# A change to a kernel

A Trainium2 kernel in raw Bass. Each change is traced through the code before it is run; then its result is given, and at the end why.

## The inputs

From the reference program:

~~~python
D_MODEL = 1024
BATCH = 1
SEQ = 128
DEPTH = 2
DEC_BATCH = 1
DEC_SEQ = 256
PAST_LEN = 128
GRID_W = 64
N_MIXERS = 2
N_HYENA_LAYERS = (DEPTH + 1) // 2
N_ATTN_LAYERS = DEPTH // 2
SHORT_CONV = 3
FILTER_HIDDEN = 64
N_BANDS = 16
POS_EMB_DIM = 1 + 2 * N_BANDS
DECAY_TARGET = 1e-2
FAST_DECAY_PCT = 0.3
SLOW_DECAY_PCT = 1.5
N_HEADS = 16
HEAD_DIM = D_MODEL // N_HEADS
WIN_ROWS = 8
WIN_COLS = 16
Q_BLOCK = 128
N_GROUPS = 4
EXPERTS_PER_GROUP = 4
N_EXPERTS = N_GROUPS * EXPERTS_PER_GROUP
TOP_K = 2
D_EXPERT = 512
DEEPNORM_ALPHA = (2 * DEPTH) ** 0.25
DEEPNORM_BETA = (8 * DEPTH) ** -0.25
LN_EPS = 1e-5
kernel_name = 'hybrid_hyena_natten_hmoe_diffusion_step'
~~~

The reference program's inputs, by name, type and shape:

~~~text
x_prompt: float32 [1, 128, 1024]
x_sample: float32 [1, 256, 1024]
cache_k: float32 [1, 1, 16, 128, 64]
cache_v: float32 [1, 1, 16, 128, 64]
c: float32 [1, 1024]
c_ctx: float32 [1024]
w_ada: float32 [2, 1024, 6144]
b_ada: float32 [2, 6144]
ln_g: float32 [2, 2, 1024]
ln_b: float32 [2, 2, 1024]
hy_w_in: float32 [1, 1024, 3072]
hy_b_in: float32 [1, 3072]
hy_conv_w: float32 [1, 3, 3072]
hy_conv_b: float32 [1, 3072]
hy_f_w1: float32 [1, 33, 64]
hy_f_b1: float32 [1, 64]
hy_f_w2: float32 [1, 64, 64]
hy_f_b2: float32 [1, 64]
hy_f_w3: float32 [1, 64, 2048]
hy_f_freq: float32 [1, 64]
hy_decay: float32 [1, 2048]
hy_d: float32 [1, 1024]
hy_w_out: float32 [1, 1024, 1024]
hy_b_out: float32 [1, 1024]
na_w_qkv: float32 [1, 1024, 3072]
na_b_qkv: float32 [1, 3072]
na_rpb: float32 [1, 16, 15, 31]
na_w_out: float32 [1, 1024, 1024]
na_b_out: float32 [1, 1024]
moe_w_group: float32 [2, 1024, 4]
moe_b_group: float32 [2, 4]
moe_w_expert: float32 [2, 1024, 16]
moe_b_expert: float32 [2, 16]
moe_w_up: float32 [2, 16, 1024, 1024]
moe_w_down: float32 [2, 16, 512, 1024]
~~~

## The kernel

This version passes the check below. Parts that the changes do not touch are left out, as marked.

~~~python
import itertools
import math
from contextlib import ExitStack
import numpy as np
import concourse.bass as bass
from concourse import mybir
D = 1024
KT = D // 128
PROMPT, SAMPLE = 128, 256
TOK = PROMPT + SAMPLE
TT = TOK // 128
COND = [0, 1, 1]
# ... lines 13 to 27 left out
TOKENS_AT = [slice(1, 1 + PROMPT), *(slice(PROMPT + 2 + k, PROMPT + 2 + k + 255, 2) for k in range(2))]
NEG = -1.0e30
RING = 6
EXTRA = 5
ADA_W, IN_W, OUT_W, QKV_W = 12, 6, 2, 6
MOE_W = 3 * EXPERTS
COND_SEG = [("cond0", 0, 0), ("cond1", 0, 1), ("cond2", 0, 2), ("cond3", 0, 3), ("cond4", 0, 11),
            ("cond5", 1, 0), ("cond6", 1, 1), ("cond7", 1, 2), ("cond8", 1, 3)]
DOTS = [[4, 5, 6, 7, 8, 9, 10], [4, 5, 6, 7, 8, 9, 10, 11]]
# ... lines 37 to 44 stand in the diff
def place_weights():
    free, held, last, loads = list(range(RING)), [], {}, {}
    for name in LOAD_ORDER:
        n = PIECES.get(name, 1)
        W_AT[name] = len(W_SLOT)
        if name.startswith("moe"):
            turn = free + [RING + 1, RING + 2, RING, RING + 3, RING + 4]
# ... lines 52 to 67 left out
def ending(l):
    return [(f"out{l}_00", 1), (f"out{l}_01", 1), (f"out{l}_10", 1), (f"xf{l}_0", 2), (f"out{l}_11", 1), (f"logit{l}_0", 1), (f"tok{l}_0", 2),
            (f"out{l}_20", 1), (f"xf{l}_1", 2), (f"out{l}_21", 1), (f"logit{l}_1", 1), (f"tok{l}_1", 2),
            (f"gf{l}", 1), (f"xf{l}_2", 2), (f"logit{l}_2", 1), (f"tok{l}_2", 2), (f"rank{l}", 1)]
G_AT = {}
_at = 0
for _name, _n in [("mlp0", 1), ("decay0", 1), ("decay1", 1), ("mlp1", 1), ("decay2", 1), ("decay3", 1),
                  ("cond0", 1), ("filt0", 4), ("cond0_sum", 1), ("cond1", 1), ("filt1", 4), ("cond1_sum", 1),
                  ("cond2", 1), ("filt2", 4), ("cond2_sum", 1), ("cond3", 1), ("cond3_sum", 1), ("xm0", 8),
                  *[p for s in range(IN_W) for p in ((f"in_{s}", 4), *([(f"filtK{q}", 4) for q in range(3)] if s == 0 else []))
                    if s < 5],
# ... lines 79 to 93 stand in the diff
V_ADA, V_CC, V_CS, V_BQK = 0, 96, 104, 112
V_BIN, V_CW, V_CB = 128, 152, 224
V_LNG, V_LNB = 248, 280
V_COLS = 312
MLP_W1, MLP_W2, MLP_COL = TOK, TOK + FH, TOK + 3 * FH
MLP_COLS = MLP_COL + 3
DFT_COLS = 2048
# ... lines 101 to 111 left out
def shape_constants():
# ... lines 113 to 125 left out
    for L in (PROMPT, SAMPLE):
        pos = np.arange(L, dtype=np.float32)[by_parity if L == SAMPLE else slice(None), None]
# ... lines 128 to 147 left out
def side_by_side(A, feat, cols):
    vectors = np.concatenate([A[n].reshape(-1, 128) for n in ("b_ada", "c_ctx", "c")]
                             + [A["na_b_qkv"][0, 0:2 * D].reshape(-1, 128)]
                             + [A[n].reshape(-1, 128) for n in ("hy_b_in", "hy_conv_w", "hy_conv_b", "ln_g", "ln_b")])
    first = np.concatenate([vectors.T, np.eye(128, dtype=np.float32), cols], axis=1)
# ... lines 153 to 157 left out
    for i, n in enumerate(("hy_f_b1", "hy_f_b2", "hy_f_freq")):
# ... lines 159 to 161 left out
    return {"k_first": np.ascontiguousarray(first, np.float32), "k_mlp": mlp, "k_cond": np.ascontiguousarray(conds, np.float32), **rows}
# ... lines 163 to 174 left out
def build(nc, A, y_prompt, y_sample, new_k, new_v):
# ... lines 176 to 180 left out
    with ctx:
# ... lines 182 to 184 left out
        RA = RING * 16384
        RX0 = RA + 12288 + 12384
        RTOK = RX0 + 12384
        RK = RTOK + 12288
        RM = RK + 24576
# ... lines 190 to 193 left out
        hT = at("hT", [128, KT, TOK], RA)
# ... lines 195 to 214 left out
        tok = at("tok", [128, TT, D], RTOK)
# ... lines 216 to 241 left out
        bv = at("bv", [128, D], RM + 8192)
# ... lines 243 to 260 left out
        order_key, order_rank, order_at, base_new = (at(n, [128, EXPERTS], RM + 3520 + 64 * i)
                                                     for i, n in enumerate(("order_key", "order_rank", "order_at", "base_new")))
# ... lines 263 to 292 left out
        x = at("x", [128, TT, D], o); o += 12288
        gate = at("gate", [128, 2, D], o)
# ... lines 295 to 297 left out
        skip = at("skip", [128, D], o); o += 8192
        first = at("first", [128, V_COLS + 136], o); o += 4 * V_COLS + 544
        VT, ident, cols = first[:, 0:V_COLS], first[:, V_COLS:V_COLS + 128], first[:, V_COLS + 128:V_COLS + 136]
# ... lines 301 to 310 left out
        ps = [ctx.enter_context(nc.psum_tensor(f"bank{i}", [128, 512], f32)) for i in range(8)]
        def sem(name):
            return ctx.enter_context(nc.semaphore(name))
        w_loaded = [sem(f"w_loaded{r}") for r in range(RING + EXTRA)]
        expert_done = [sem(f"expert_done{l}") for l in range(DEPTH)]
        group_ready = sem("group_ready")
        evacuated = [sem(f"evacuated{b}") for b in range(8)]
        first_in, x_in, filt_in, rows_in, rows_moe_in, moe_in, att_in, dft_in, skip_in, skip_ready = (
            sem(n) for n in ("first_in", "x_in", "filt_in", "rows_in", "rows_moe_in", "moe_in", "att_in", "dft_in", "skip_in", "skip_ready"))
        scond_ready, mod_ready, scond_zero = sem("scond_ready"), sem("mod_ready"), sem("scond_zero")
        cond_sum_ready = sem("cond_sum_ready")
        sb_ready, dot_done = sem("sb_ready"), sem("dot_done")
        ones_ready, in0_half, row_ready = sem("ones_ready"), sem("in0_half"), sem("row_ready")
        rows_landed = sem("rows_landed")
        marg_ready, mh_ready, decay_ready, taps_ready = (
            sem(n) for n in ("marg_ready", "mh_ready", "decay_ready", "taps_ready"))
        tap_ready = sem("tap_ready")
        mlp_in, dabs_in, hdif_ready = sem("mlp_in"), sem("dabs_in"), sem("hdif_ready")
        tmp_ready, Y_moved = sem("tmp_ready"), sem("Y_moved")
        mirror_ready = [sem(f"mirror_ready{h}") for h in range(2)]
        product_ready, row_summed = sem("product_ready"), sem("row_summed")
        ftmp_ready, hsum_ready = sem("ftmp_ready"), sem("hsum_ready")
        guards_ready, z_ready, z_used, u_ready = (
            sem(n) for n in ("guards_ready", "z_ready", "z_used", "u_ready"))
        var_ready, sd_ready, mean_ready, norm_done, ln_done, dve_step = (
            sem(n) for n in ("var_ready", "sd_ready", "mean_ready", "norm_done", "ln_done", "dve_step"))
        ex_ready, ex_done, M_ready, nb_ready, idx_ready = (
            sem(n) for n in ("ex_ready", "ex_done", "M_ready", "nb_ready", "idx_ready"))
        s_ready, max_ready, p_ready, rden_ready, t_ready, pv_done, o_evac, bias_in, pad_ready = (
            sem(n) for n in ("s_ready", "max_ready", "p_ready", "rden_ready", "t_ready", "pv_done", "o_evac",
                             "bias_in", "pad_ready"))
# ... lines 342 to 348 stand in the diff
        y_out, prompt_scaled, prompt_done = sem("y_out"), sem("prompt_scaled"), sem("prompt_done")
        token_rows = [nc.dram_tensor(f"token_rows{l}", [4 * TOK, D // 4], f32).ap() for l in range(DEPTH)]
        moe_sems = []
        for l in range(DEPTH):
            moe_sems.append({n: sem(f"{n}{l}") for n in (
                "oh_pair", "oh_ready", "gathered", "picks_ready", "list_summed", "list_ready", "hot_ready", "picks_step", "rows_named", "rows_stored", "x_added", "rows0_in", "rows1_in", "xgT_ready", "up_ready", "sa_ready",
                "he_ready", "heT_ready", "y_ready", "y_step", "y3_ready", "oh_first_ready", "ohT_ready", "srow_ready", "combined")})
# ... lines 356 to 360 left out
        def bank_spans(t):
            if t < 2:
                return [(bank_at(t, o), slice(256 * o, 256 * o + 256)) for o in range(4)]
            return [(ps[6 + h][:, :], slice(512 * h, 512 * h + 512)) for h in range(2)]
        def w_view(i, k, n):
            return ring[W_SLOT[i]][:, :].rearrange("p (k n) -> p k n", k=k)
        def cond_rows(l):
            return ring[W_SLOT[W_AT[f"sb{l}"]]]
        def summand(q, c):
            return cond_rows(0)[:, 3 * D:4 * D] if c == 0 else w_view(W_AT["dot0_9"], 4, D)[:, q, :]
# ... lines 371 to 374 left out
        def wait_weights(eng, i):
            eng.wait_ge(w_loaded[W_SLOT[i]], 16 * W_COUNT[i])
        def wait_group(eng, g):
            eng.wait_ge(group_ready, g + 1)
        def wait_evacuated(eng, g):
            eng.wait_ge(evacuated[g % 8], g // 8 + 1)
        def wait_all_evacuated(eng, end):
            for g in range(end - 8, end):
                wait_evacuated(eng, g)
        @block.sync
        def _(sp):
            def last_group(j):
                for seg, _, _ in COND_SEG:
                    if j == W_AT[seg]:
                        return G_AT[seg]
                for l in range(DEPTH):
                    if 0 <= j - W_AT[f"out{l}"] < OUT_W:
                        return G_AT[f"out{l}_2{j - W_AT[f'out{l}']}"]
                for s in range(IN_W):
                    if j == W_AT[f"in_{s}"]:
# ... lines 395 to 401 stand in the diff
                    return
                for l in range(DEPTH):
                    m = W_AT[f"moe{l}"]
                    if m <= j < m + MOE_W:
                        sp.wait_ge(expert_done[l], (j - m) // 3 + 1)
                        return
                    if j == W_AT[f"sb{l}"]:
# ... lines 409 to 411 left out
                    for r, n in enumerate(DOTS[l]):
                        if j == W_AT[f"dot{l}_{n}"]:
# ... lines 414 to 418 left out
                sp.wait_ge(group_ready, last_group(j) + 1)
            def load(i, src, k):
                wait_slot_free(i)
                sp.dma_start(w_view(i, k, 4096 // k), src.rearrange("(k p) n -> p k n", p=128)
# ... lines 423 to 430 left out
            def experts(l):
                up, down = A["moe_w_up"][l], A["moe_w_down"][l]
                first = W_AT[f"moe{l}"]
                def piece(i, src):
                    sp.dma_start(w_view(i, 4, 1024), src.rearrange("o (k p) n -> p (o k) n", p=128)
                                 ).then_inc(w_loaded[W_SLOT[i]], 16)
                S = moe_sems[l]
                def wait_used(i):
                    e, c = divmod(i, 3)
# ... lines 440 to 444 left out
                for i in range(MOE_W):
                    e, c = divmod(i, 3)
# ... lines 447 to 450 left out
                    if e < FIRST:
                        who = slice(e, e + 1)
                    elif c == 0:
                        who = bass.ds(sp.value_load(NBi[0:1, NB_ID + e:NB_ID + e + 1], min_val=0, max_val=EXPERTS - 1), 1)
                    if i < RING:
                        wait_slot_free(first + i)
                    elif i == RING and l == 0:
                        for j in range(KT):
                            wait_evacuated(sp, G_AT["inv"] + j)
                    elif i == RING or i == RING + 1:
                        sp.wait_ge(group_ready, G_AT[f"out{l}_21"] + 1)
                        if l == 1:
                            sp.wait_ge(kv_out, 32)
                    elif i == RING + 2:
                        sp.wait_ge(group_ready, G_AT[f"tok{l}_2"] + 2)
                        sp.wait_ge(ln_done, TT * (2 * l + 1))
                    elif i == RING + 3:
                        sp.wait_ge(S["rows_stored"], 48)
                        sp.wait_ge(S["gathered"], 1)
                    elif i == RING + 4:
                        sp.wait_ge(S["x_added"], 1)
                    elif i >= RING + EXTRA:
                        wait_used(i - RING - EXTRA)
                    piece(first + i, up[who, c * 512:(c + 1) * 512, :] if c < 2 else down[who, :, :])
            def rows_after_experts(l):
                sp.wait_ge(expert_done[l], EXPERTS - 1)
                for src, r in ((A["ln_g"][l, 1], 1), (A["ln_b"][l, 1], 2)):
                    sp.dma_start(rows_moe[:, r, :], bass.AP(src.tensor, src.offset, [[0, 128], [1, D]])).then_inc(rows_moe_in, 16)
            def cond(k):
                seg, l, n = COND_SEG[k]
                load(W_AT[seg], A["w_ada"][l][:, n * 512:(n + 1) * 512], 8)
            def load_named(name):
# ... lines 483 to 485 left out
                elif name == "in_0":
                    i = W_AT[name]
                    wait_slot_free(i)
                    for b, landed in enumerate((in0_half, w_loaded[W_SLOT[i]])):
                        sp.dma_start(w_view(i, 8, 512)[:, 4 * b:4 * b + 4, :],
                                     A["hy_w_in"][0][512 * b:512 * b + 512, 0:512].rearrange("(k p) n -> p k n", p=128)).then_inc(landed, 16)
                elif kind == "in":
                    load(W_AT[name], A["hy_w_in"][0][:, int(n) * 512:(int(n) + 1) * 512], 8)
                elif kind == "qkv":
                    load(W_AT[name], A["na_w_qkv"][0][:, int(n) * 512:(int(n) + 1) * 512], 8)
                elif kind.startswith("dot"):
                    l = int(kind[3:])
                    r = 512 * (int(n) - DOTS[l][0])
                    load(W_AT[name], A[f"k_ada{l}"][r:r + 512, :], 4)
                else:
                    i = W_AT[name]
                    wait_slot_free(i)
                    sp.dma_start(ring[W_SLOT[i]][:, 0:2 * D], bass.AP(A["k_cond"].tensor, A["k_cond"].offset, [[0, 128], [1, 2 * D]])
                                 ).then_inc(w_loaded[W_SLOT[i]], 16)
            sp.dma_start(first[:], A["k_first"]).then_inc(first_in, 16)
            sp.dma_start(mlp[:], A["k_mlp"]).then_inc(mlp_in, 16)
            sp.dma_start(dabs[0:1, :], bass.AP(A["hy_decay"].tensor, A["hy_decay"].offset, [[0, 1], [1, 2 * D]])).then_inc(dabs_in, 16)
            for d in range(2):
                sp.dma_start(fw3[d * FH:(d + 1) * FH, :], A["hy_f_w3"][0][:, d * D:(d + 1) * D]).then_inc(filt_in, 16)
# ... lines 510 to 515 left out
            for name in LOAD_ORDER[LOAD_ORDER.index("in_0"):LOAD_ORDER.index("out0")]:
                load_named(name)
                if name == "in_0":
                    sp.dma_start(dft[:], A["k_dft"]).then_inc(dft_in, 16)
                    sp.wait_ge(group_ready, G_AT["decay3"] + 1)
                    sp.dma_start(skip[0:1, :], bass.AP(A["hy_d"].tensor, A["hy_d"].offset, [[D, 1], [1, D]])).then_inc(skip_in, 16)
            for s in range(OUT_W):
# ... lines 523 to 529 stand in the diff
                load(W_AT["out1"] + s, A["na_w_out"][0][:, s * 512:(s + 1) * 512], 8)
            experts(1)
            rows_after_experts(1)
            for h in range(2):
                hs = slice(h * 512, (h + 1) * 512)
                sp.wait_ge(ln_done, 3 * TT + 1 + h)
                sp.dma_start(y_sample[0, 128:256, hs], x[:, 2, hs]).then_inc(y_out, 16)
            for h in range(2):
                hs = slice(h * 512, (h + 1) * 512)
                sp.wait_ge(prompt_done, h + 1)
                sp.dma_start(y_prompt[0, :, hs], x[:, 0, hs]).then_inc(y_out, 16)
            for h in range(2):
                hs = slice(h * 512, (h + 1) * 512)
# ... lines 543 to 546 left out
        def _(pool):
            def row_to_all(dst, src, n):
                return pool.dma_start(dst, bass.AP(src.tensor, src.offset, [[0, 128], [1, n]]))
            for n in range(6):
                t, h = divmod(n, 2)
# ... lines 552 to 561 left out
            i = W_AT["dot0_9"]
            wait_weights(pool, i)
            pool.wait_ge(sb_ready, 1)
            for k in range(8):
                q, c = divmod(k, 2)
                if c == 0 and q > 0:
                    pool.wait_ge(row_summed, 2 * q - 1)
                nc.gpsimd.tensor_tensor(summand(q, c), w_view(i, 4, D)[:, q, :], cond_rows(0)[:, c * D:(c + 1) * D], ALU.mult
                                        ).then_inc(product_ready, 1)
            def mirrored(r):
                hs = slice(0, 512)
# ... lines 573 to 577 left out
            for n in range(5):
                h, q = divmod(n, 3)
                hs = slice(h * 512, (h + 1) * 512)
# ... lines 581 to 587 left out
            def load_rows(l, bias):
                row_to_all(rows[:, 0, :], bias, D).then_inc(rows_in, 16)
                row_to_all(rows[:, 1, :], A["ln_g"][l, 0], D).then_inc(rows_in, 16)
            def load_beta(l):
                row_to_all(row_beta[:], A["ln_b"][l, 0], D).then_inc(rows_in, 16)
            def moe_side(l):
# ... lines 594 to 596 left out
                row_to_all(br[:, 0:4], A["moe_b_group"][l], 4).then_inc(moe_in, 16)
                row_to_all(br[:, 4:20], A["moe_b_expert"][l], 16).then_inc(moe_in, 16)
# ... lines 599 to 604 left out
                for t in range(TT):
                    for h in range(2):
                        wait_evacuated(pool, G_AT[f"tok{l}_{t}"] + h)
                    pool.dma_start(token_rows[l][512 * t:512 * t + 512, :].rearrange("(p j) n -> p (j n)", j=4), tok[:, t, :]
# ... lines 609 to 636 left out
                load_group(1, slice(1, 2), 1)
                load_group(2, slice(2, 3), 0)
                pool.wait_ge(nb_ready, l + 1)
                pool.wait_ge(evacuated[G_AT[f"gf{l}"] % 8], G_AT[f"gf{l}"] // 8 + 1)
                total = pool.value_load(NBi[0:1, NB_ALL:NB_ALL + 1], min_val=EXPERTS, max_val=MAX_BLOCKS)
                with pool.Fori(0, total >> 1) as i:
                    for b in range(2):
                        pool.wait_ge(S["xgT_ready"], i * 2 + b + 2)
                        load_group(i * 2 + b + 3, bass.ds(i * 2 + b + 3, 1), 1 - b)
            pool.wait_ge(group_ready, G_AT["inv"] + KT)
# ... lines 647 to 657 stand in the diff
                n = 128 if u < PAIRS else 384
                pool.wait_ge(rden_ready, u + 1)
                p = P[:, u % 3, 0, 0:n]
                nc.gpsimd.tensor_scalar_mul(p, p, den[:, 2 * u:2 * u + 1]).then_inc(scaled[0], 1)
            pool.wait_ge(o_evac, 6)
            pool.wait_ge(kv_out, 32)
# ... lines 664 to 667 left out
            for h in range(2):
                hs = slice(h * 512, (h + 1) * 512)
# ... lines 670 to 674 left out
        def _(pe):
            def bank(g):
                if g >= 8:
                    wait_evacuated(pe, g - 8)
                return ps[bank_of(g)]
            def mm(out, lhsT, rhs, first=True, last=True):
                return nc.tensor.matmul(out, lhsT, rhs, start=first, stop=last)
            def cond_rows_of(k):
                name, l, n0 = COND_SEG[k]
                i = W_AT[name]
                out = bank(G_AT[name])
                wait_weights(pe, i)
                w = w_view(i, 8, 512)
                for j in range(KT):
                    q = slice(32 * (j % 4), 32 * (j % 4) + 32)
                    last = mm(out[q, :], scond[:, j, :], w[:, j, :], j < 4, j >= 4)
                last.then_inc(group_ready, 1)
            def cond_sum_of(k):
                name, l, n0 = COND_SEG[k]
                out = bank(G_AT[f"{name}_sum"])
                wait_evacuated(pe, G_AT[name])
                for f in range(4):
                    last = mm(out[:, 2 * f:2 * f + 2], arow_at[l][:, n0 % 2, f * 128:(f + 1) * 128], cond_sum[:])
                last.then_inc(group_ready, 1)
            def gates(name, l, first_col, conds=(0, 1)):
                for c in conds:
                    for h in range(2):
                        g = G_AT[name] + 2 * (c - conds[0]) + h
                        out = bank(g)
                        for j in range(4):
                            col = mod[l][:, first_col + 4 * h + j, c:c + 1]
                            last = mm(out[:, j * 128:(j + 1) * 128], col.to_broadcast([128, 128]), ident[:])
                        last.then_inc(group_ready, 1)
            def transpose_tiles(name, src, count):
                for j in range(count):
                    out = bank(G_AT[name] + j)
                    for t in range(TT):
                        last = nc.tensor.transpose(out[:, t * 128:(t + 1) * 128], src[:, t, j * 128:(j + 1) * 128], ident[:])
                    last.then_inc(group_ready, 1)
            def turn_tile(name, src, t):
                for h in range(2):
                    out = bank(G_AT[name] + h)
                    for j in range(4):
                        last = nc.tensor.transpose(out[:, j * 128:(j + 1) * 128], src(4 * h + j, t), ident[:])
                    last.then_inc(group_ready, 1)
            def x_block(j, t):
                return x[:, t, j * 128:(j + 1) * 128]
            def to_tokens(name, src):
                for t in range(TT):
                    for h in range(2):
                        out = bank(G_AT[name] + 2 * t + h)
                        for j in range(4):
                            last = nc.tensor.transpose(out[:, j * 128:(j + 1) * 128], src(4 * h + j, t), ident[:])
                        last.then_inc(group_ready, 1)
            pe.wait_ge(mlp_in, 16)
            mm(bank(G_AT["mlp0"])[0:FH, 0:TOK], fw1, feat).then_inc(group_ready, 1)
            pe.wait_ge(row_ready, 1)
            pe.wait_ge(ones_ready, 1)
            def spread_decay(c):
                mm(bank(G_AT[f"decay{c}"])[:, :], ones[:], dabs[0:1, 512 * c:512 * c + 512]).then_inc(group_ready, 1)
            def filter_taps(t):
                for h in range(2):
                    for d in range(2):
                        f = slice(d * FH, (d + 1) * FH)
                        mm(bank(G_AT[f"filt{t}"] + 2 * h + d)[:, :], mh2[f, t * 128:(t + 1) * 128],
                           fw3[f, h * 512:(h + 1) * 512]).then_inc(group_ready, 1)
# ... lines 741 to 743 left out
            mm(bank(G_AT["mlp1"])[:, 0:TOK], fw2, mh1[:]).then_inc(group_ready, 1)
# ... lines 745 to 761 left out
            def spectrum_into(out, q, h, cos_src, sin_src):
                cs = slice(h * 512, (h + 1) * 512)
                for r, src in enumerate((cos_src, sin_src)):
# ... lines 765 to 770 left out
                    last.then_inc(group_ready, 1)
            pe.wait_ge(x_in, 32)
            transpose_tiles("xm0", x, KT)
            for s in range(IN_W):
                i = W_AT[f"in_{s}"]
                w = w_view(i, 8, 512)
                if s == 0:
                    pe.wait_ge(in0_half, 16)
                    for k in range(KT):
# ... lines 780 to 782 left out
                        for f in range(4):
                            last = mm(bank(G_AT["in_0"] + f)[:, 0:TOK], w[:, k, f * 128:(f + 1) * 128], hT0[:, k, :], k == 0, k == KT - 1)
                            if k == KT - 1:
                                last.then_inc(group_ready, 1)
                else:
                    wait_weights(pe, i)
                for f in range(4 if s > 0 else 0):
# ... lines 790 to 792 left out
                    last.then_inc(group_ready, 1)
                if s == 0:
# ... lines 795 to 799 left out
                    for h in range(2):
                        cs = slice(h * 512, (h + 1) * 512)
                        for r, src in enumerate((hsum, hdif)):
                            for k in range(2):
                                mm(bank(G_AT[f"filtK{1 + h}"] + 2 * r + k)[:, :], (Cs, Ss)[r][:, k, 0:128], src[:, 1 + k, cs]
                                   ).then_inc(group_ready, 1)
# ... lines 806 to 824 left out
            def sample_back(j):
# ... lines 826 to 831 left out
                last.then_inc(group_ready, 1)
# ... lines 833 to 845 left out
            wait_all_evacuated(pe, G_AT["out0_00"])
            def project_out(l, src):
                def half(t, h):
# ... lines 849 to 854 left out
                    last.then_inc(group_ready, 1)
                def turn(t):
                    for h in range(2):
# ... lines 858 to 861 left out
                        last.then_inc(group_ready, 1)
                def logits(t):
# ... lines 864 to 868 left out
                    last.then_inc(group_ready, 1)
# ... lines 870 to 892 left out
                last.then_inc(group_ready, 1)
# ... lines 894 to 896 left out
            def moe(l):
# ... lines 898 to 901 left out
                wait_evacuated(pe, G_AT[f"tok{l}_1"] + 1)
# ... lines 903 to 915 left out
                last.then_inc(group_ready, 1)
                wait_all_evacuated(pe, G_AT[f"rank{l}"] + 1)
                first = W_AT[f"moe{l}"]
                def combine(done, end=False):
                    for r in range(TT):
                        if r == 2:
                            pe.wait_ge(S["combined"], done)
                        for term in range(3):
                            for o in range(4):
                                t = ((2, 0, 1), (0, 1, 2))[o % 2][r]
                                last = mm(bank_at(t, o), ohT[32 * o:32 * o + 32, t, :], y3[32 * o:32 * o + 32, term, :], False,
# ... lines 927 to 932 left out
                def expert(e, nb, base):
                    i0 = first + 3 * e
# ... lines 935 to 937 left out
                    wup = [w_view(i0 + c, 4, 1024) for c in range(2)]
                    wd = w_view(i0 + 2, 4, 1024)
                    groups = (0, nb) if e < EXPERTS - 1 else (0, whole_pairs(base + nb) - base)
                    with pe.Fori(*groups) as b:
                        w1 = base + b + 1
                        pe.wait_ge(S["xgT_ready"], w1)
                        for k in range(KT):
# ... lines 945 to 947 left out
                            for q in range(4):
                                last = mm(ps[0][32 * q:32 * q + 32, 0:256].rearrange("s (g n) -> s g n", n=32),
# ... lines 950 to 956 left out
                        for q in range(4):
                            for o in range(4):
                                last = mm(ps[1][32 * o:32 * o + 32, 0:256], heT[:, 32 * q:32 * q + 32],
                                          wd[:, q, 256 * o:256 * o + 256], q == 0, q == 3)
                        last.then_inc(S["y_ready"], 1)
                    mm(ps[0][0:2, 0:2], ident[:, 0:2], ident[:, 0:2]).then_inc(expert_done[l], 1)
                    return nb_next
                pe.wait_ge(S["oh_ready"], 1)
                for t in range(TT):
                    for j in range(4):
                        last = mm(ps[1][32 * j:32 * j + 32, 0:256], hot[:, t, :], tok[:, t, 256 * j:256 * j + 256], t == 0, t == TT - 1)
# ... lines 968 to 970 left out
                for k in range(2):
                    for t in range(TT):
                        last = mm(ps[6 + k][:, t * 128:(t + 1) * 128], idxf[:, k, t:t + 1].to_broadcast([128, 128]), ident[:])
# ... lines 974 to 978 left out
                for n in range(2 * TT):
                    for j in range(4):
                        mm(ps[1][32 * j:32 * j + 32, 256:256 + LIST], oh_tok[:, n // TT, n % TT, :], in_group[:, n, :],
                           n == 0, n == 2 * TT - 1)
                for c in range(2):
                    picks = [n for n in range(2 * TT) if COND[n % TT] == c]
                    at_ = 256 + LIST * (1 + c)
                    for n in picks:
                        for j in range(4):
                            last = mm(ps[1][32 * j:32 * j + 32, at_:at_ + LIST], oh2[:, n // TT, n % TT, :], in_weight[:, n, :],
# ... lines 989 to 992 left out
                for h in range(2):
                    last = mm(ps[6 + h][:, :], eye_alpha[:], x[:, 2, 512 * h:512 * h + 512], True, False)
# ... lines 995 to 1005 left out
                combine(total * 2 + 1, True).then_inc(acc_ready, 1)
# ... lines 1007 to 1009 left out
            cond_rows_of(8)
            cond_sum_of(7)
            cond_sum_of(8)
            for k in (7, 8):
                wait_evacuated(pe, G_AT[f"cond{k}_sum"])
            pe.wait_ge(norm_done, 2 * TT + 2)
# ... lines 1016 to 1044 stand in the diff
                    last = nc.tensor.transpose(out[:, j * 128:(j + 1) * 128], kT[:, 4 * h + j, 0:128], ident[:])
                last.then_inc(group_ready, 1)
            pe.wait_ge(mod_ready, 5)
# ... lines 1048 to 1054 stand in the diff
                if u >= 2:
                    pe.wait_ge(p_ready if u - 2 < PAIRS else max_ready, 2 * (u - 1))
                S = [ps[2 * (u % 2) + i] for i in range(2)]
                d = [slice(DH * i, DH * i + DH) for i in range(2)]
                q = [qT[d[i], j, t * 128:(t + 1) * 128] for i in range(2)]
                if t == 0:
                    for i in range(2):
                        last = mm(S[i][:, 0:PROMPT], q[i], kT[d[i], j, 0:PROMPT])
                else:
                    for i in range(2):
                        mm(S[i][:, 0:SAMPLE], q[i], kT[d[i], j, PROMPT:TOK])
                    for i in range(2):
                        last = mm(S[i][:, SAMPLE:SAMPLE + PAST], q[i], kctxT[d[i], j, :])
                last.then_inc(s_ready, 1)
            def flip(u):
# ... lines 1070 to 1074 left out
                for i in range(2):
                    for c in range(1 if u < PAIRS else 3):
                        cs = slice(c * 128, (c + 1) * 128)
                        last = nc.tensor.transpose(ps[4 + i][:, cs], P[:, u % 3, i, cs], ident[:])
                last.then_inc(t_ready, 1)
            def weigh(u):
                t, j = divmod(u, PAIRS)
# ... lines 1082 to 1086 left out
                values = [tok[:, 0, :]] if t == 0 else [tok[:, 1, :], tok[:, 2, :], vctx[:, :]]
                for c, val in enumerate(values):
                    for i in range(2):
                        hs = slice((2 * j + i) * DH, (2 * j + i + 1) * DH)
                        last = mm(ps[6 + quad % 2][DH * i:DH * i + DH, (u % 4) * 128:(u % 4 + 1) * 128], val[:, hs],
                                  PT[:, u % 2, i, c * 128:(c + 1) * 128], c == 0, c == len(values) - 1)
# ... lines 1093 to 1104 left out
        def _(act):
# ... lines 1106 to 1109 left out
            def cond_rows_copied(k):
# ... lines 1111 to 1113 left out
                nc.scalar.activation(arow_at[l][:, n0 % 2, :], ps[bank_of(g)][:, :], ACT.Copy).then_inc(evacuated[g % 8], 1)
            def cond_sum_copied(k):
# ... lines 1116 to 1118 left out
                nc.scalar.activation(mod[l][:, 4 * n0:4 * n0 + 4, :].rearrange("p f c -> p (f c)"), ps[bank_of(g)][:, 0:8],
                                     ACT.Copy).then_inc(evacuated[g % 8], 1)
# ... lines 1121 to 1139 left out
            def condition_rows(l):
                wait_weights(act, W_AT[f"sb{l}"])
                both = cond_rows(l)[:, 0:2 * D]
                nc.scalar.activation(both, both, ACT.Silu).then_inc(sb_ready, 1)
            def spectrum_copied(q, r, h, g):
                wait_group(act, g)
                nc.scalar.activation(K[:, q, r, h * 512:(h + 1) * 512], ps[bank_of(g)][:, :], ACT.Copy).then_inc(evacuated[g % 8], 1)
            def modulate_odd(name, l, shift, scale, dst=hT):
                for j in range(1, KT, 2):
# ... lines 1149 to 1153 left out
                    last.then_inc(evacuated[g % 8], 1)
# ... lines 1155 to 1174 left out
            for n in range(24):
# ... lines 1176 to 1182 left out
                last.then_inc(evacuated[g % 8], 1)
# ... lines 1184 to 1199 left out
            for n in range(6):
                g = G_AT["ut"] + n
                wait_group(act, g)
                nc.scalar.activation(tok[:, n // 2, (n % 2) * 512:(n % 2 + 1) * 512], ps[bank_of(g)][:, :], ACT.Copy
                                     ).then_inc(evacuated[g % 8], 1)
# ... lines 1205 to 1213 left out
            def center_tile(n, t):
                act.wait_ge(mean_ready, TT * n + t + 1)
                spans = [(x[:, t, hs], hs) for hs in (slice(0, 512), slice(512, 1024))] if n % 2 == 0 else bank_spans(t)
                for i, (src, cs) in enumerate(spans):
# ... lines 1218 to 1220 left out
            def modulate_upper(name, l, shift, scale, t):
# ... lines 1222 to 1224 left out
                for j in range(4):
                    last = nc.scalar.activation(hT[:, 4 + j, t * 128:(t + 1) * 128], ps[bank_of(g)][:, j * 128:(j + 1) * 128], ACT.Identity,
                                                bias=mod[l][:, shift + 4 + j, c:c + 1], scale=mod[l][:, scale + 4 + j, c:c + 1])
                last.then_inc(evacuated[g % 8], 1)
            def rows_of(l, t):
                for h in range(2):
                    g = G_AT[f"tok{l}_{t}"] + h
                    wait_group(act, g)
                    nc.scalar.activation(tok[:, t, :].rearrange("a (j m p) -> a m j p", j=4, m=KT)[:, 4 * h:4 * h + 4, :, :],
                                         ps[bank_of(g)][:, :].rearrange("a (m j p) -> a m j p", m=4, j=4), ACT.Copy
                                         ).then_inc(evacuated[g % 8], 1)
            def moe(l):
# ... lines 1237 to 1246 left out
                nc.scalar.activation(gate_s[:].rearrange("p c n -> p (c n)"), ps[bank_of(g)][:, :], ACT.Copy).then_inc(evacuated[g % 8], 1)
# ... lines 1248 to 1264 left out
                act.wait_ge(acc_ready, l + 1)
# ... lines 1266 to 1282 left out
                if l == 0:
                    act.wait_ge(mod_ready, 4)
                    modulate_upper("xm1_1", 1, 0, 8, 1)
                    modulate_upper("xm1_2", 1, 0, 8, 2)
# ... lines 1287 to 1289 left out
            act.wait_ge(eps_ready, 1)
            act.wait_ge(mod_ready, 2)
            moe(0)
            condition_rows(1)
            for j in range(KT):
                g = G_AT["qk"] + KT + j
# ... lines 1296 to 1303 stand in the diff
                g = G_AT["kctx"] + h
                wait_group(act, g)
                nc.scalar.activation(kst[:, h * 512:(h + 1) * 512], ps[bank_of(g)][:, :], ACT.Copy).then_inc(evacuated[g % 8], 1)
            for h in range(2):
                wait_evacuated(act, G_AT["kctx"] + h)
            act.dma_start(new_k[0, 0].rearrange("h t d -> t h d"), kst[:].rearrange("t (h d) -> t h d", d=DH)
                          ).then_inc(kv_out, 16)
            units = TT * PAIRS
            def exponentials(u):
                for i in range(2):
                    m = slice(2 * u + i, 2 * u + i + 1)
# ... lines 1315 to 1337 left out
            act.wait_ge(kv_out, 32)
        @block.vector
        def _(dve):
# ... lines 1341 to 1352 left out
            def cond_done(l, first, to, seg):
                if seg is not None:
                    wait_all_evacuated(dve, seg)
                link(v.tensor_tensor(mod[l][:, first:to, :], mod[l][:, first:to, :],
                                     VT[:, V_ADA + 48 * l + first:V_ADA + 48 * l + to].unsqueeze(2
                                     ).to_broadcast([128, to - first, 2]), ALU.add))
                for a in (8, 32):
                    if first <= a < to:
# ... lines 1361 to 1367 left out
            def dot_row(l, r):
                p, q = divmod(r, 4)
                n = DOTS[l][p]
                i = W_AT[f"dot{l}_{n}"]
# ... lines 1372 to 1375 left out
                scratch = cond_rows(l)[:, 2 * D:3 * D]
                for c in range(2):
                    ins = v.tensor_tensor_reduce(scratch, w_view(i, 4, D)[:, q, :], cond_rows(l)[:, c * D:(c + 1) * D], 1.0, 0.0,
# ... lines 1379 to 1393 left out
            for n in range(2):
# ... lines 1395 to 1398 left out
                v.tensor_scalar(arg, ps[bank_of(g)][p, 0:TOK], fcol[p, n:n + 1], fcol[p, 2:3], ALU.add, ALU.mult
                                ).then_inc(evacuated[g % 8], 1)
# ... lines 1401 to 1406 left out
                for c in (2 * n, 2 * n + 1):
                    g = G_AT[f"decay{c}"]
                    wait_group(dve, g)
                    v.tensor_copy(dabs[:, 512 * c:512 * c + 512], ps[bank_of(g)][:, :]).then_inc(evacuated[g % 8], 1)
            for t in range(TT):
                dve.wait_ge(decay_ready, t + 1)
                for h in range(2):
# ... lines 1414 to 1418 left out
                    for d in range(2):
                        wait_group(dve, g + d)
                        v.tensor_tensor(ftmp[n % 2][:, d, :], ps[bank_of(g + d)][:, :],
                                        decay[:, t, d * D + h * 512:d * D + (h + 1) * 512], ALU.mult
                                        ).then_inc(evacuated[(g + d) % 8], 1)
# ... lines 1424 to 1430 left out
            def sample_spectrum(h):
                hs = slice(h * 512, (h + 1) * 512)
                for r in range(2):
# ... lines 1434 to 1438 left out
                    v.tensor_tensor(odd, a, b, ALU.subtract).then_inc(evacuated[g % 8], 1)
            cond_done(0, 0, 16, G_AT["cond3_sum"] + 1)
            v.memset(credit[:, 3:4], 0.0).then_inc(mod_ready, 1)
            def gates(name):
                for n in range(4):
                    g = G_AT[name] + n
                    wait_group(dve, g)
                    v.tensor_copy(gate[:, n // 2, (n % 2) * 512:(n % 2 + 1) * 512], ps[bank_of(g)][:, :]).then_inc(evacuated[g % 8], 1)
            def modulate_even(name, l, shift, scale, dst=hT):
                for j in range(0, KT, 2):
# ... lines 1449 to 1453 left out
                    last.then_inc(evacuated[g % 8], 1)
# ... lines 1455 to 1481 left out
            for n in range(6):
# ... lines 1483 to 1492 left out
                v.tensor_tensor(Y[:, q, 1, hs], uc[:, :], K[:, q, 1, hs], ALU.mult).then_inc(evacuated[gc % 8], 1)
                dve.wait_ge(evacuated[gc % 8], gc // 8 + 1)
                v.tensor_tensor(ytmp[n % 2][:, 1, :], us[:, :], K[:, q, 0, hs], ALU.mult).then_inc(evacuated[(gc + 1) % 8], 1)
# ... lines 1496 to 1513 left out
            for j in range(KT):
# ... lines 1515 to 1517 left out
                v.tensor_tensor(yT[:, j, PROMPT:].rearrange("p (m s) -> p s m", s=2),
                                ps[bank_of(g)][:, PROMPT:TOK].rearrange("p (s m) -> p s m", s=2),
                                x0T[:, j, PROMPT + 2:PROMPT + 2 + SAMPLE].rearrange("p (m s) -> p s m", s=2), ALU.mult
                                ).then_inc(evacuated[g % 8], 1)
# ... lines 1522 to 1534 left out
            def modulate_lower(name, l, shift, scale, t, half=0):
# ... lines 1536 to 1542 left out
                last.then_inc(evacuated[g % 8], 1)
            def add_logits(l, t):
# ... lines 1545 to 1548 left out
                ins.then_inc(evacuated[g % 8], 1)
                dve.wait_ge(evacuated[g % 8], g // 8 + 1)
            def residual(l):
# ... lines 1552 to 1562 left out
                def add_projection(t):
                    for h in range(OUT_W):
# ... lines 1565 to 1567 left out
                        v.tensor_tensor(tmp[:, h, :], ps[bank_of(g)][:, :], gate[:, COND[t], hs], ALU.mult).then_inc(evacuated[g % 8], 1)
# ... lines 1569 to 1591 left out
            def moe(l):
# ... lines 1593 to 1631 left out
                v.scalar_tensor_tensor(out=pos[:], in0=nbase[:, 16:32].unsqueeze(1).to_broadcast([128, TT, 16]),
                                       scalar=float(SLOT_TOK), in1=rk, op0=ALU.mult, op1=ALU.add).then_inc(evacuated[g % 8], 1)
# ... lines 1634 to 1738 left out
                dve.wait_ge(acc_ready, l + 1)
                for t in range(TT):
                    spans = bank_spans(t)
                    for i, (src, _) in enumerate(spans):
# ... lines 1743 to 1747 left out
                if l == 0:
                    cond_done(1, 0, 16, G_AT["cond8_sum"] + 1)
                    v.memset(credit[:, 4:5], 0.0).then_inc(mod_ready, 1)
                    center(2 * l + 1, 2)
            residual(0)
            moe(0)
            modulate_lower("xm1_0", 1, 0, 8, 0)
# ... lines 1755 to 1765 stand in the diff
                v.tensor_scalar(qT[:, j, :], ps[bank_of(g)][:, 0:TOK], VT[:, V_BQK + j:V_BQK + j + 1], DH ** -0.5,
                                ALU.add, ALU.mult).then_inc(evacuated[g % 8], 1)
                for r in (2 * j, 2 * j + 1):
                    dot_row(1, r)
            for r in range(2 * KT, DOT_ROWS[1]):
# ... lines 1771 to 1783 stand in the diff
                    wait_group(dve, g)
                    v.tensor_copy(gate[:, c, h * 512:(h + 1) * 512], ps[bank_of(g)][:, :]).then_inc(evacuated[g % 8], 1)
            units = TT * PAIRS
            def maximum(u):
                dve.wait_ge(s_ready, u + 1)
                for i in range(2):
# ... lines 1790 to 1812 left out
            def heads_out(w):
                t, half = divmod(w, 2)
# ... lines 1815 to 1835 left out
            for h in range(2):
                hs = slice(h * 512, (h + 1) * 512)
                v.scalar_tensor_tensor(out=x[:, 2, hs], in0=x[:, 2, hs], scalar=sd[:, 0, 2:3], in1=rows_moe[:, 2, hs],
                                       op0=ALU.mult, op1=ALU.add).then_inc(ln_done, 1)
            for h in range(2):
                hs = slice(h * 512, (h + 1) * 512)
# ... lines 1842 to 1844 left out
_INS = ["x_prompt", "x_sample", "cache_k", "cache_v", "c", "c_ctx", "w_ada", "b_ada", "ln_g", "ln_b",
        "hy_w_in", "hy_b_in", "hy_conv_w", "hy_conv_b", "hy_f_w1", "hy_f_b1", "hy_f_w2", "hy_f_b2", "hy_f_w3",
        "hy_f_freq", "hy_decay", "hy_d", "hy_w_out", "hy_b_out",
        "na_w_qkv", "na_b_qkv", "na_rpb", "na_w_out", "na_b_out",
        "moe_w_group", "moe_b_group", "moe_w_expert", "moe_b_expert", "moe_w_up", "moe_w_down"]
_OUTS = [("y_prompt", (1, PROMPT, D)), ("y_sample", (1, SAMPLE, D)),
         ("new_k", (1, 1, HEADS, PROMPT, DH)), ("new_v", (1, 1, HEADS, PROMPT, DH))]
def kernel(**inputs):
# ... lines 1853 to 1857 left out
    arrays["cache_kT"] = np.ascontiguousarray(arrays.pop("cache_k")[0, 0].transpose(0, 2, 1).reshape(D, PAST))
    tables, feat, cols = shape_constants()
    arrays.update(tables)
    arrays.update(side_by_side(arrays, feat, cols))
# ... lines 1862 to 1869 left out
~~~

## The check

Each version is built for the chip and then run in the instruction-level simulator with its race detector on. The run must end, and the outputs must be finite and agree with the reference within bounds. A version can fail by a data race, a semaphore race, a deadlock, NaN or inf, wrong values, a read of memory that it has not written, or a refusal by the build. The simulator fills memory that was never written with NaN and refuses most reads of bytes that still belong to an earlier tile. The race detector takes semaphore waits and drains, with what follows from them, as order. Queue order serves between TensorE's matmuls and transposes, except in the row-tile case below; on another engine it does not order a compute instruction's write after an earlier compute instruction's read, whatever the distance. It also counts as data races, when nothing orders them, two engines on one PSUM bank and 32-partition quadrant, reads included; two matmuls from different row tiles of one tiling mode into one bank and quadrant; and two Pool instructions in which different Q7 cores both read or both write the same 16 partitions, the cores being counted from each operand's start partition. A wait on an engine's compute instruction covers its earlier compute instructions. Most reads of SBUF or PSUM bytes last written under another tensor's name are refused, padding included.

## Change 1, to the kernel above

~~~diff
--- before.py
+++ after.py
@@ -37,8 +37,8 @@
 DOT_ROWS = [4 * len(pieces) for pieces in DOTS]
 LOAD_ORDER = ["cond0", "cond1", "cond2", "cond3", "in_0", "sb0", "dot0_4", "in_1", "dot0_5", "dot0_6", "in_2", "dot0_7", "in_3", "dot0_8",
               "in_4", "dot0_9", "cond4", "in_5", "dot0_10", "cond5", "cond6", "out0", "moe0", "cond7", "cond8",
-              "sb1", "qkv_0", "dot1_4", "dot1_5", "qkv_1", "dot1_6", "dot1_7", "qkv_2", "dot1_8", "dot1_9", "qkv_3", "dot1_10", "dot1_11",
-              "qkv_4", "qkv_5", "out1", "moe1"]
+              "sb1", "qkv_4", "dot1_4", "qkv_0", "dot1_5", "qkv_1", "dot1_6", "dot1_7", "qkv_2", "dot1_8", "dot1_9", "qkv_3", "dot1_10", "dot1_11",
+              "qkv_5", "out1", "moe1"]
 LAST_DOTS = [f"dot{l}_{DOTS[l][-1]}" for l in range(DEPTH)]
 PIECES = {"out0": OUT_W, "out1": OUT_W, "moe0": MOE_W, "moe1": MOE_W}
 W_AT, W_SLOT, W_COUNT, W_PREV = {}, [], [], []
@@ -79,15 +79,18 @@
                   ("cond4", 1), ("in_5", 4), ("cond4_sum", 1), ("cond5", 1),
                   ("ut", 6), ("cond5_sum", 1), ("cond6", 1), *[(f"dft{n}", 2) for n in range(6)], ("cond6_sum", 1),
                   ("inv", 8), ("gm0", 4), *ending(0),
-                  ("cond7", 1), ("cond8", 1), ("cond7_sum", 1), ("cond8_sum", 1), ("xm1_0", 2), ("xm1_1", 2), ("xm1_2", 2), ("qk", 16), ("v", 6), ("kctx", 2), ("gm1a", 2), ("gm1b", 2), *ending(1)]:
+                  ("cond7", 1), ("cond8", 1), ("cond7_sum", 1), ("cond8_sum", 1), ("xm1_0", 2), ("xm1_1", 2), ("v_00", 1), ("xm1_2", 2), ("v_01", 1), ("v_02", 1),
+                  ("qk", 16), ("v_10", 1), ("v_11", 1), ("v_12", 1), ("kctx", 2), ("gm1a", 2), ("gm1b", 2), *ending(1)]:
     G_AT[_name] = _at
     _at += _n
 APART = {G_AT[f"cond{k}{part}"]: k - 7 for k in (7, 8) for part in ("", "_sum")}
+APART.update({G_AT[name] + h: 2 * t + h for t, name in enumerate(("xm1_0", "xm1_1", "xm1_2")) for h in range(2)})
+APART.update({G_AT[f"v_0{t}"]: t for t in range(3)})
 def bank_of(g):
     if g in APART:
         return APART[g]
     shift = 0
-    for first, fixed, bank in (("out0_00", "xf0_2", 4), ("xm1_0", "xm1_0", 0), ("out1_00", "xf1_2", 4)):
+    for first, fixed, bank in (("out0_00", "xf0_2", 4), ("qk", "qk", 6), ("out1_00", "xf1_2", 4)):
         if g >= G_AT[first]:
             shift = bank - G_AT[fixed] % 8
     return (g + shift) % 8
@@ -342,7 +345,7 @@
         pt_ready = [sem(f"pt_ready{i}") for i in range(2)]
         scaled = [sem(f"scaled{i}") for i in range(2)]
         bias_in = [sem(f"bias_in{i}") for i in range(3)]
-        kv_out = sem("kv_out")
+        kv_out, bv_in = sem("kv_out"), sem("bv_in")
         spread_ready, spread_evac, wk_ready, acc_ready, eye_ready, eps_ready = (
             sem(n) for n in ("spread_ready", "spread_evac", "wk_ready", "acc_ready", "eye_ready", "eps_ready"))
         row_scaled = sem("row_scaled")
@@ -395,7 +398,7 @@
                         return G_AT[f"in_{s}"] + 3
                 for s in range(QKV_W):
                     if j == W_AT[f"qkv_{s}"]:
-                        return G_AT["qk"] + 4 * s + 3 if s < 4 else G_AT["v"] + TT * (s - 4) + TT - 1
+                        return G_AT["qk"] + 4 * s + 3 if s < 4 else G_AT[f"v_{s - 4}2"]
             def wait_slot_free(i):
                 j = W_PREV[i]
                 if j is None:
@@ -523,7 +526,7 @@
                 load(W_AT["out0"] + s, A["hy_w_out"][0][:, s * 512:(s + 1) * 512], 8)
             experts(0)
             for name in LOAD_ORDER[LOAD_ORDER.index("cond7"):LOAD_ORDER.index("out1")]:
-                if name == "qkv_1":
+                if name == "qkv_0":
                     rows_after_experts(0)
                 load_named(name)
             for s in range(OUT_W):
@@ -647,11 +650,12 @@
             load_rows(0, A["hy_b_out"])
             load_beta(0)
             moe_side(0)
+            pool.wait_ge(acc_ready, 1)
+            row_to_all(bv[:], A["na_b_qkv"][:, 2 * D:3 * D], D).then_inc(bv_in, 16)
             pool.wait_ge(ln_done, TT * 2)
             pool.dma_start(kctxT[:], A["cache_kT"].rearrange("(k p) t -> p k t", p=128)).then_inc(att_in, 16)
             pool.dma_start(vctx[:].rearrange("t (h d) -> t h d", d=DH),
                            A["cache_v"][0, 0].rearrange("h t d -> t h d")).then_inc(att_in, 16)
-            row_to_all(bv[:], A["na_b_qkv"][:, 2 * D:3 * D], D).then_inc(att_in, 16)
             pool.wait_ge(rows_landed, 1)
             nc.gpsimd.memset(bm[:, :, :, SAMPLE:], 0.0).then_inc(pad_ready, 1)
             for u in range(TT * PAIRS):
@@ -1016,29 +1020,43 @@
             turn_tile("xm1_0", x_block, 0)
             pe.wait_ge(norm_done, 2 * TT + 4)
             turn_tile("xm1_1", x_block, 1)
+            def value_steps(h, t, ks):
+                w = w_view(W_AT[f"qkv_{4 + h}"], 8, 512)
+                out = ps[bank_of(G_AT[f"v_{h}{t}"])]
+                for k in ks:
+                    last = mm(out[:, :], hT[:, k, t * 128:(t + 1) * 128], w[:, k, :], k == 0, k == KT - 1)
+                if k == KT - 1:
+                    last.then_inc(group_ready, 1)
+            wait_weights(pe, W_AT["qkv_4"])
+            wait_evacuated(pe, G_AT["xm1_0"])
+            value_steps(0, 0, range(4))
             pe.wait_ge(norm_done, 2 * TT + 6)
+            wait_evacuated(pe, G_AT["xm1_0"] + 1)
             turn_tile("xm1_2", x_block, 2)
-            for t in range(TT):
-                for h in range(2):
-                    wait_evacuated(pe, G_AT[f"xm1_{t}"] + h)
+            value_steps(0, 0, range(4, KT))
+            for h in range(2):
+                wait_evacuated(pe, G_AT["xm1_1"] + h)
+            value_steps(0, 1, range(KT))
+            for h in range(2):
+                wait_evacuated(pe, G_AT["xm1_2"] + h)
+            value_steps(0, 2, range(KT))
             for s in range(4):
                 i = W_AT[f"qkv_{s}"]
                 wait_weights(pe, i)
                 w = w_view(i, 8, 512)
                 for f in range(4):
                     out = bank(G_AT["qk"] + 4 * s + f)
+                    if s == 0 and f >= 2:
+                        wait_evacuated(pe, G_AT[f"v_0{f - 2}"])
+                    elif s == 1 and f == 0:
+                        wait_evacuated(pe, G_AT["v_02"])
                     for k in range(KT):
                         last = mm(out[:, 0:TOK], w[:, k, f * 128:(f + 1) * 128], hT[:, k, :], k == 0, k == KT - 1)
                     last.then_inc(group_ready, 1)
-            for h in range(2):
-                i = W_AT[f"qkv_{4 + h}"]
-                wait_weights(pe, i)
-                w = w_view(i, 8, 512)
-                for t in range(TT):
-                    out = bank(G_AT["v"] + TT * h + t)
-                    for k in range(KT):
-                        last = mm(out[:, :], hT[:, k, t * 128:(t + 1) * 128], w[:, k, :], k == 0, k == KT - 1)
-                    last.then_inc(group_ready, 1)
+            wait_weights(pe, W_AT["qkv_5"])
+            for t in range(TT):
+                bank(G_AT[f"v_1{t}"])
+                value_steps(1, t, range(KT))
             for h in range(2):
                 out = bank(G_AT["kctx"] + h)
                 for j in range(4):
@@ -1048,7 +1066,7 @@
             gates("gm1a", 1, 16, (0,))
             gates("gm1b", 1, 16, (1,))
             wait_all_evacuated(pe, G_AT["out1_00"])
-            pe.wait_ge(att_in, 48)
+            pe.wait_ge(att_in, 32)
             units = TT * PAIRS
             def scores(u):
                 t, j = divmod(u, PAIRS)
@@ -1296,8 +1314,8 @@
                 wait_group(act, g)
                 nc.scalar.activation(kT[:, j, :], ps[bank_of(g)][:, 0:TOK], ACT.Identity,
                                      bias=VT[:, V_BQK + KT + j:V_BQK + KT + j + 1]).then_inc(evacuated[g % 8], 1)
-            for g in (G_AT["v"], G_AT["v"] + TT):
-                wait_evacuated(act, g)
+            for h in range(2):
+                wait_evacuated(act, G_AT[f"v_{h}0"])
             act.dma_start(new_v[0, 0].rearrange("h t d -> t h d"), tok[:, 0, :].rearrange("t (h d) -> t h d", d=DH)
                           ).then_inc(kv_out, 16)
             for h in range(2):
@@ -1755,11 +1773,19 @@
             modulate_lower("xm1_0", 1, 0, 8, 0, 1)
             modulate_lower("xm1_1", 1, 0, 8, 1)
             modulate_lower("xm1_2", 1, 0, 8, 2)
+            def values(h, t):
+                g = G_AT[f"v_{h}{t}"]
+                hs = slice(h * 512, (h + 1) * 512)
+                wait_group(dve, g)
+                v.tensor_tensor(tok[:, t, hs], ps[bank_of(g)][:, :], bv[:, hs], ALU.add).then_inc(evacuated[g % 8], 1)
             dve.wait_ge(rows_moe_in, 32)
             for t in range(TT):
                 wait_group(dve, G_AT[f"xm1_{t}"] + 1)
                 affine_g(t, rows_moe)
                 affine_b(t, rows_moe[:, 2, :])
+            dve.wait_ge(bv_in, 16)
+            for t in range(TT):
+                values(0, t)
             for j in range(KT):
                 g = G_AT["qk"] + j
                 wait_group(dve, g)
@@ -1771,13 +1797,8 @@
                 dot_row(1, r)
             cond_done(1, 16, 48, None)
             v.memset(credit[:, 4:5], 0.0).then_inc(mod_ready, 1)
-            dve.wait_ge(att_in, 48)
-            for n in range(6):
-                g = G_AT["v"] + n
-                h, t = divmod(n, TT)
-                hs = slice(h * 512, (h + 1) * 512)
-                wait_group(dve, g)
-                v.tensor_tensor(tok[:, t, hs], ps[bank_of(g)][:, :], bv[:, hs], ALU.add).then_inc(evacuated[g % 8], 1)
+            for t in range(TT):
+                values(1, t)
             for c, name in enumerate(("gm1a", "gm1b")):
                 for h in range(2):
                     g = G_AT[name] + h
~~~

### Trace

1. Hunks in order.
   - `LOAD_ORDER`: `qkv_4` moves to just after `sb1`; `qkv_0` follows `dot1_4`.
   - `G_AT`: `v` splits into six groups, three of them among `xm1` and before `qk`. `APART` fixes banks for `xm1_*` and `v_0*`; `bank_of` anchors `qk` at bank 6.
   - New semaphore `bv_in`; `last_group` for `qkv_4` and `qkv_5`.
   - SP: `rows_after_experts(0)` is triggered at `qkv_0`.
   - Pool: `bv` is loaded after `acc_ready` 1, on its own semaphore.
   - PE: `value_steps`; column half 0 of v runs before qk, half 1 after; `att_in` 48 becomes 32.
   - ACT: waits name `v_00` and `v_10`.
   - DVE: `values(0, t)` before the Q loop, `values(1, t)` after; the `att_in` wait is removed.

2. Group numbers. Let X be `G_AT["xm1_0"]`. Then `xm1_0` is X, X+1; `xm1_1` X+2, X+3; `v_00` X+4; `xm1_2` X+5, X+6; `v_01` X+7; `v_02` X+8; `qk` X+9..X+24; `v_1*` X+25..X+27; `kctx` X+28, X+29; the gates X+30..X+33; `out1_00` X+34. The old total was 6+16+6+2+4 = 34, so later indices keep their values.

3. Does PE increment `group_ready` in that order? No. `value_steps(0, 0, range(4))` increments nothing, because its last `k` is 3. Then `turn_tile("xm1_2", ...)` increments twice, and only then does the second half of `v_00` increment. Starting at X+4, the count is X+5 after `xm1_2` half 0, X+6 after half 1, and X+7 after `v_00`.
   - A reader of `xm1_2` half 0 waits for X+6, when both transposes are done. A reader of half 1 waits for X+7, which is late but safe.
   - `values(0, 0)` waits only for X+5, reached before `v_00` is complete. DVE, however, first runs `wait_group(dve, G_AT[f"xm1_{t}"] + 1)` for t = 2, which needs X+7, the `v_00` increment itself. That line closes the early read.
   - All increments come from PE, whose matmuls complete in program order per the Trainium skill's page "TensorE: Matmul & The Clock Gate", so no rival increment can meet the wait.

4. Does the late X+7 hang anything? ACT's `modulate_upper("xm1_2", ...)` needs it. Between the transposes and the rest of `v_00`, PE has no wait; `wait_evacuated(pe, G_AT["xm1_0"] + 1)` stands before them and is met by DVE's `modulate_lower("xm1_0", 1, 0, 8, 0, 1)`, which needs only X+2. There is no cycle.

5. Banks. `xm1` takes 0..5 as before; `v_00`, `v_01`, `v_02` take 0, 1, 2.
   - `v_00` enters bank 0 after `wait_evacuated(pe, G_AT["xm1_0"])`. `v_01` enters bank 1 after X+1 is evacuated. `v_02` enters bank 2 after both halves of `xm1_1`.
   - The open `v_00` accumulation is interrupted only by transposes in banks 4 and 5. The Trainium skill's PSUM page limits a first matmul's clearing to its own bank, so the partial sum survives.
   - Q0, Q1 use 6, 7. Q2 uses 0, guarded by `v_00`; Q3 uses 1, guarded by `v_01`; Q4 uses 2, guarded by `v_02` at s = 1, f = 0. Q5..Q7 use 3, 4, 5, whose `xm1` readers PE has already awaited.
   - From K0 on, `g - 8` is the same bank: K0 6, `v_10` 6, `v_12` 0, `kctx` 1 and 2, the gates 3..6.

6. Counts in `evacuated[g % 8]`. `value_steps` bypasses `bank`, so predecessors need checking. X+4 follows X-4, `cond7`, awaited in `cond_sum_of`. X+7 follows X-1, `cond8_sum`, awaited before `xm1_0`. X+8 follows X, awaited before `v_00`. Q0 waits for X+1, Q3 for X+4, Q6 for X+7, Q7 for X+8. For half 1, `bank(G_AT[f"v_1{t}"])` is called for its wait. Each residue rises in group order.

7. hT readiness. `v_00` for k = 0..3 needs tile 0's lower half, awaited; k = 4..7 needs the upper half, awaited before `xm1_2`. `v_01` waits for both halves of `xm1_1`, `v_02` for both of `xm1_2`, so every Q matmul sees all three tiles. Writes still in progress touch other columns.

8. Weights and deadlock. The slot rule of `place_weights` is partly left out. With `sb1` held and the other slots taken in rotation, `dot1_6` would follow `qkv_4`, which is done at `v_02`, reached without any later load. `dot1_7` would follow `dot1_4`, used at Q j = 0, 1 from `qkv_0`; `dot1_8` follows `dot1_5`, j = 2, 3; `dot1_9` follows `qkv_1`; `qkv_5` follows `dot1_8`, used after the Q loop. Each release precedes its need.
   DVE now waits for `rows_moe_in` before evacuating v, and PE needs that evacuation at Q2. SP issues those rows before `qkv_0`, waiting only for `expert_done`. The chain ends there.

9. `last_group` for `qkv_4` is `v_02`, waiting for X+9; all three column-half-0 readers are finished then. For `qkv_5` it is `v_12`. Both names exist in `G_AT`.

10. `bv` lies at RM+8192, 4096 bytes. Its DMA used to wait for `ln_done` 6; now it waits for `acc_ready`, the last combine. Could it overwrite bytes still in use? Layer 0's scratch that feeds the experts has drained through PE by then. The candidate left is `rows_moe`, which DVE reads in `affine_b` just before `values`. Its address is in the omitted lines, so overlap can be neither shown nor excluded; the remaining risk is here. The read of `bv` itself is ordered by `dve.wait_ge(bv_in, 16)`.

11. `att_in` now receives two DMAs, 32, matching PE's wait. The removed DVE wait for 48 served `bv`, now covered by `bv_in`; `vctx` and `kctxT` are read by PE after its own wait. Omitted waits on `att_in` cannot be checked.

12. tok. `values(0, t)` writes columns 0..511 earlier than before. Its layer-0 users (the hot matmuls, the row store, expert slots over those bytes) precede `acc_ready`, which DVE awaits in `moe(0)`. ACT stores tile 0 only after `v_00` and `v_10` are evacuated. A DVE add with one PSUM and one SBUF input is legal.

13. Weighing. The riskiest printed access is DVE's read of `v_00`, whose own wait is one increment pair early; the preceding wait for `xm1_2` + 1 closes it. The `bv` placement is unresolved but shows no fault in the printed lines. The forecast is that the version passes.

Verdict before the run: it passes the check (chance of passing: 73 in 100).

### Result

The version failed with a data race.

~~~text
RaceCondition: Single-core race (core 0)
READ(kT_70) without proper synchronization with prior op WRITE(kT_70) which is Activation instruction #222, but this READ is only synchronized with Activation instructions through #221.
Prior Instruction I-8583 : ACT Activation wait:S[group_ready]>=156 out=[dt.float32@kT_70_set+1920:[[3072, 128], [1, 384]]] in=[dt.float32@bank3_set:[[512, 128], [1, 384]], dt.float32@first_161_set+125:[[448, 128], [1, 1]], 1, 0] func=ActivationFunctionType.Identity  update:S[evacuated3]++1
Current Instruction I-5211 :  PE Matmult out=[dt.float32@bank2_set+128:[[512, 128], [1, 128]]] in=[dt.float32@first_161_set+312:[[448, 128], [1, 128]], dt.float32@kT_70_set+1920:[[3072, 128], [1, 128]]] start_tensor_calc=True stop_tensor_calc=True is_transpose=True tile_size=(128, 128) tile_position=(0, 0) 
~~~

## Trying a fix

The PE transpose reads `kT_70` at +1920, row 5 of 384 (K5), into bank 2 at column 128: `kctx`, h = 1, j = 1. ACT #222 writes that row from bank 3 after `group_ready` 156; PE's waits cover ACT only through #221. With `xm1_0` at X, K5 is X+22. The kctx loop orders its reads only through `bank`, which waits for `g - 8`. The new `G_AT` row moves `qk` from X+6 to X+9, leaving `kctx` at X+28. Half 1 formerly waited for X+21 as K7; X+21 is now K4, although it reads K4..K7. Half 0 still reaches K3, X+20, exactly. The repair must await each half's last K row; doing so by name at the reads keeps the new order. `scores` is covered by `wait_all_evacuated`.

~~~diff
--- before.py
+++ after.py
@@ -1060,4 +1060,5 @@
             for h in range(2):
                 out = bank(G_AT["kctx"] + h)
+                wait_evacuated(pe, G_AT["qk"] + KT + 4 * h + 3)
                 for j in range(4):
                     last = nc.tensor.transpose(out[:, j * 128:(j + 1) * 128], kT[:, 4 * h + j, 0:128], ident[:])
~~~

Half 1 now waits for X+24, K7's evacuation, and one engine's wait covers its earlier K writes; half 0 repeats X+20. The count is exact: Q7 at X+16 precedes K7, and X+32 comes later in PE. ACT can finish K7 without kctx, so no cycle forms. Banks and totals stay unchanged. What remains is a fault hidden behind this one, such as an overlap or an `att_in` wait in left-out lines, which keeps the chance below certainty. Chance of passing: 82 in 100.

The patched version passed the check.

The run confirms that with the added wait no race on `kT` is left and nothing further fails; the patched version was not run on a chip. The patch cures the fault: half 1 now waits for K7, the last block it reads. For half 0 the line repeats the wait on X+20 that `bank` already makes, so only half 1 needed it. The early half of v and its order stay. In half 1 the transposes of K4 to K6 also wait for K7, which their data does not need; the bank wait before the change held them in the same way.

## Why change 1 failed

The rule that decides is that engines are ordered only by semaphores (the Trainium skill's architecture page). Before the change the distance between `qk` and `kctx` protected the read: the bank waits then happened to name K6 and K7. A chip could transpose stale bytes of `kT` into `new_k` whenever ACT lags; the `v_1*` matmuls in between may often hide it.

The trace in hindsight. Step 5 went wrong by omission. It wrote "`kctx` 1 and 2" and "From K0 on, `g - 8` is the same bank", which settles only that the PSUM banks are free. No step asked what the `kctx` transposes read, although `kT[:, 4 * h + j, 0:128]` stands in the printed kernel, on the line right after the PE hunk that ends with the `kctx` loop. Its writer, `nc.scalar.activation(kT[:, j, :], ...)`, stands in the ACT hunk.

Step 2 had the group numbers from which the lost cover follows by subtracting 8.

Step 13 named the `v_00` read as riskiest; its closing by the `xm1_2` wait holds, but the ranking and the forecast of a pass were wrong, since the `kctx` read was never weighed. Step 10's "the remaining risk is here" was wrong for the same reason. The `bv` placement left open in step 10 is the same in the patched version, which passed, and so no fault to this check. The other counts, in steps 3, 5 and 6, hold on recount.

To carry over. When groups are reordered in a rotating bank scheme, recompute for each later reader which group its `g - 8` wait now names, and check that this or another wait still covers the SBUF data it reads and not only its bank.
